# A change to a kernel

A Trainium2 kernel in raw Bass. Each change is traced through the code before it is run; then its result is given, and at the end why.

## The inputs

From the reference program:

~~~python
D_MODEL = 2048
BATCH = 1
SEQ = 256
DEPTH = 2
GRID_W = 64
CTX_LEN = 256
HD = 64
H_A = 8
D_A = H_A * HD
H_B = 12
HKV_B = 4
D_B = H_B * HD
KV_B = HKV_B * HD
H_C = 6
NOPE_C = 128
ROPE_DIM = 64
QK_C = NOPE_C + ROPE_DIM
V_C = 128
D_C = H_C * V_C
Q_LORA = 768
KV_LORA = 512
D_MIX = D_A + D_B + D_C
N_IN = 3 * D_A + D_B + 2 * KV_B + Q_LORA + KV_LORA + ROPE_DIM + D_MIX
NA_ROWS = 8
NA_COLS = 16
SW_WINDOW = 128
SW_BLOCK = 128
Q_BLOCK = 128
ROPE_BASE = 10000.0
ADA_SCALE = 0.5
EPS = 1e-6
NEG_INF = -1e30
DEPTH_2 = 1
N_META = 16
POOL_WIDTH = D_MODEL
POOL_WINDOWS = (2, 4, 8, 16)
N_POOL_GROUPS = len(POOL_WINDOWS)
POOL_GROUP = POOL_WIDTH // N_POOL_GROUPS
CONV_WIDTH = D_MODEL
CONV_K = 3
N_BRANCHES = 2
FFN_HIDDEN = ((8 * D_MODEL // 3 + 255) // 256) * 256
IN_PROJ_WIDTH = POOL_WIDTH + 3 * CONV_WIDTH + N_BRANCHES * D_MODEL
_drawn_inputs = setup_inputs
def setup_inputs(seed=0):
    out = dict(first_inputs(seed))
    for name, value in second_inputs(seed + 1).items():
        if name != "x":
            out[name + "_2"] = value
    return out
def setup_inputs(seed=0):
    import zlib
    import numpy as np
    out = dict(_drawn_inputs(seed))
    spreads = {}
    factors = {'norm_w': 8.0,
     'b_ada': 8.0,
     'qn_a': 8.0,
     'kn_a': 8.0,
     'rpb_a': 8.0,
     'qn_b': 8.0,
     'kn_b': 8.0,
     'sink_b': 8.0,
     'qa_norm': 8.0,
     'kva_norm': 8.0,
     'w_qb': 3.327,
     'qn_c': 8.0,
     'kn_c': 8.0,
     'norm_mix_g_2': 2.993,
     'b_gate_2': 8.0,
     'pool_scale_2': 47.021,
     'norm_ffn_g_2': 20.173,
     'norm_final_g_2': 7.772}
    for name, (base, spread) in spreads.items():
        noise = np.random.default_rng([zlib.crc32(name.encode()), seed]).standard_normal(out[name].shape)
        drawn = base * np.exp(spread * noise) if base else spread * noise
        out[name] = __import__('jax').numpy.asarray(drawn.astype(out[name].dtype))
    for name, factor in factors.items():
        out[name] = (out[name] * factor).astype(out[name].dtype)
    return out
~~~

## The kernel

This version passes the check below. Parts that the changes do not touch are left out, as marked.

~~~python
import concourse.bass as bass
import numpy as np
from concourse import mybir
F32 = mybir.dt.float32
F32R = mybir.dt.float32r
ALU = mybir.AluOpType
ACT = mybir.ActivationFunctionType
AXX = mybir.AxisListType.X
P = 128
D = 2048
DT = D // P
L = 256
DEPTH = 2
# ... lines 14 to 26 left out
NEG = -1e30
BIG = 3e38
CH = 1024
RAW = 4
# ... lines 31 to 37 stand in the diff
UNITS = (("B", 0), ("B", 1), ("C", 0), ("B", 2), ("B", 3), ("C", 1), ("B", 4), ("B", 5), ("A", 0), ("C", 2), ("A", 1),
         ("A", 2), ("A", 3))
def rows_of(kind, tile):
    return {"A": [tile], "B": [4 + tile], "C": [10 + 2 * tile, 11 + 2 * tile]}[kind]
Y_ORDER = [y for unit in UNITS for y in rows_of(*unit)]
def table(fields):
    at, out = 0, {}
# ... lines 45 to 48 left out
CONST, NCONST = table([
    ("ident", P), ("fold", HD), ("band", 5 * P), ("cols", GRID_W), ("cos", 2 * HD), ("sin", 2 * HD), ("mean", 1), ("sum4", 2),
    ("eps", 1)])
PARAM, NPARAM = table([
    ("b_ada", 2 * 48), ("norm_w", 2 * DT), ("qn_a", 2), ("kn_a", 2), ("qn_b", 2), ("kn_b", 2),
# ... lines 54 to 56 left out
class Sig:
    known = False
    def __init__(self, nc, name, step=1):
        self.sem, self.step, self.n, self.table = nc.alloc_semaphore(name), step, 0, {}
    def up(self, *keys):
        self.n += self.step
        for k in keys:
            self.table[k if isinstance(k, tuple) else (k,)] = self.n
        return self.sem, self.step
    def at(self, *key):
        return self.sem, self.table[key] if Sig.known else 0
    def last(self):
        return self.sem, self.n
class Quiet:
    def then_inc(self, sem, step):
        return self
    def wait_ge(self, sem, n):
        return self
# ... lines 75 to 78 left out
class Group:
    def __init__(self, kind, layer, index, kt, width, cols, n, x, pieces, source, ready=None):
        self.kind, self.layer, self.index, self.kt, self.width, self.cols = kind, layer, index, kt, width, cols
        self.n, self.x, self.pieces, self.source, self.ready = n, x, pieces, source, ready
        self.kpc = CH // width
        self.nch = -(-kt // self.kpc)
        self.base = self.before = self.after = self.id = None
X_KINDS = ("ckv", "cq0", "cq1", "kvb", "qb", "ka", "qa", "va", "wqb", "wkvb")
def cols_of(a, n, step=HD):
    return [(c, c + step) for c in range(a, a + n, step)]
def layer_groups(l):
    qa, ka, va = 0, 512, 1024
    qb, kb, vb = 1536, 2304, 2560
    cq, ckv, kpe, z = 2816, 3584, 4096, 4160
    nq = L if l else 2 * L
    tq, tk = nq // P, 4
    hb = [(qb + h * HD, qb + h * HD + HD) for h in B_ORDER]
# ... lines 96 to 109 stand in the diff
    for i in range(3):
        second.append(Group("wkvb", l, i, 4, 512, cols_of(512 * i, 512), 512, "ckv", tk + 2, "w_kvb",
                            "ckv" if i == 0 else None))
    for i in range(4):
        third.append(Group("wout", l, i, DT, 512, [(512 * i, 512 * i + 512)], nq, "y", 4, "w_out",
                           "y" if i == 0 else None))
    return first, second, third
def tail_groups():
# ... lines 118 to 120 left out
    for g in range(4):
        mix.append(Group("u", None, g, DT, 512, span(512 * g), L + WINDOWS[g], "hn", 4, "w_in_2", "hn_mix" if g == 0 else None))
    for j in range(4):
        mix.append(Group("gc", None, j, DT, 512, span(2 * D + 512 * j), L + 2, "hn", 1, "w_in_2"))
        if j == 0:
            for g in range(4):
                mix.append(Group("ya", None, g, 4, 512, [(0, 512)], L, "pooled", 1, "pool_w_2", "pooled"))
        mix.append(Group("v", None, j, DT, 512, span(3 * D + 512 * j), L + 2, "hn", 1, "w_in_2"))
        mix.append(Group("gb", None, j, DT, 512, span(D + 512 * j), L, "latent", 4, "w_in_2"))
    for j in range(4):
        mix.append(Group("ga", None, j, DT, 512, span(4 * D + 512 * j), L, "latent", 4, "w_in_2"))
        mix.append(Group("gbr", None, j, DT, 512, span(5 * D + 512 * j), L, "latent", 1, "w_in_2"))
        mix.append(Group("mix", None, j, DT, 512, span(512 * j), L, "conv", 4, "conv_out_w_2",
                         "conv" if j == 0 else None))
    for j in range(4):
        mix.append(Group("wo", None, j, DT, 512, span(512 * j), L, "mixed", 4, "w_o_2", "mixed" if j == 0 else None))
    for g in range(FT // 2):
        ffn.append(Group("ffn", None, g, DT, 512, [(256 * g, 256 * g + 256), (FFN + 256 * g, FFN + 256 * g + 256)], L,
# ... lines 139 to 144 left out
        self.kind, self.tile = UNITS[unit]
        self.layer, self.s, self.unit, self.stream, self.qt = layer, s, unit, stream, qt
        self.nk = 256 if stream else 512
        self.k0 = 256 if stream else 0
# ... lines 149 to 157 left out
class Plan:
    def __init__(self):
        self.steps, self.splits, self.groups, self.loads = [], [], [], []
        self.pending, self.turn, self.owner = [], 0, {0: None, 4: None}
        self.queue, self.at, self.left = [], 0, {}
    def add(self, *step):
        self.steps.append(step)
    def split(self):
        if self.at < len(self.queue):
            g, c = self.queue[self.at]
            self.at += 1
            m = len(self.splits)
            self.splits.append((g, c, len(self.loads)))
            self.loads.append((g, c))
            self.add("split", m)
    def enqueue(self, groups):
        for g in groups:
            g.id, g.m0 = len(self.groups), len(self.queue)
            self.groups.append(g)
            self.queue += [(g, c) for c in range(g.nch)]
    def gemm(self, groups):
        for _ in self.chunks(groups):
            pass
    def chunks(self, groups, made_before=0):
        for g in groups:
            g.base = 4 * self.turn
            self.turn ^= 1
            g.before, self.owner[g.base] = self.owner[g.base], g
        for g, after in zip(groups, groups[1:] + [None]):
            g.after, g.starts = None, True
            done = 0
            waiting, self.pending = self.pending, []
            made = made_before if g is groups[0] else 0
            for c in range(g.nch):
                if g.ready in ("h", "hn_mix", "hn_ffn", "cq", "y"):
                    upto = min(g.kt, 2 * c + 4)
                    for k in range(made, upto):
                        self.add("make", g, k)
                    made = upto
                if g.kind == "wqb" and (g.index == 1 or g.index == 2 and c == 0):
                    self.add("make_kv", g.layer, 3 * (g.index - 1) + c)
                while len(self.splits) < g.m0 + c + 1 + LEAD and self.at < len(self.queue):
                    self.split()
                if c == g.nch - 1 and after is not None and done == len(waiting):
                    g.after = after
                self.add("chunk", g, c)
                if g.kind in ("wout", "wo", "down") and g.index == 2 and c == 0:
                    self.add("sqrt_table")
                upto = -(-(c + 1) * len(waiting) // g.nch)
                for p in waiting[done:upto]:
                    self.add("evac", *p)
                done = upto
                yield c
            self.pending = [(g, p) for p in range(g.pieces)]
        for g in groups:
            if g.after is not None:
                g.after.starts = False
    def flush(self):
        for p in self.pending:
            self.add("evac", *p)
        self.pending = []
    def ada(self, g, c):
        self.add("ada", g, c, len(self.loads))
        self.loads.append(("ada", g, c))
def make_plan():
    pl = Plan()
    every = []
    layers = [layer_groups(l) for l in range(DEPTH)]
    mix, ffn = tail_groups()
    for first, second, third in layers:
        every += first + second + third
# ... lines 229 to 245 stand in the diff
            pl.add("ada_turn", full.pop())
    def ada_some(n):
        for _ in range(n):
# ... lines 249 to 259 stand in the diff
        pl.add("barrier", ("gemm", l))
        pl.left[l] = pl.owner
        pl.turn, pl.owner = 0, {0: None, 4: None}
        slots = slots_of(l)
        for s in range(len(slots)):
            if s:
                pl.add("score", l, slots, s)
            ada_turn()
            if s < len(ADA_PACE[l]):
                ada_some(ADA_PACE[l][s])
# ... lines 270 to 272 left out
            if s >= len(slots) - 3:
                pl.add("make", third[0], s - len(slots) + 3)
        chunks = pl.chunks(third, 3)
        for s in range(len(slots), len(slots) + 4):
            pl.add("att", l, slots, s)
            next(chunks)
# ... lines 279 to 284 stand in the diff
    pl.flush()
    pl.add("ffn")
    pl.gemm(ffn)
# ... lines 288 to 290 left out
def build(nc, d):
    pl = make_plan()
# ... lines 293 to 298 left out
    a_ev, v_ev, p_ev, e_ev = sig("a_ev"), sig("v_ev"), sig("p_ev"), sig("e_ev")
# ... lines 300 to 314 left out
        at = place[0]
# ... lines 316 to 323 left out
    param = own("param", [P, NPARAM])
    ada = own("ada", [P, 2 * 48, 2])
    amul = own("amul", [P, DT, 2])
# ... lines 327 to 343 left out
    HF = sb("hi_f", [P, DT, 512], F32, block)
# ... lines 345 to 354 left out
    SC = sb("scr", [P, 12, 512], F32, s_at)
# ... lines 356 to 379 left out
    SCALED = sb("scaled", [P, DT, L], F32, hn_at + 4 * N2 * 4)
    CV = sb("cv", [P, 4, N2 + 2], F32, block + 5 * NB)
    PS = nc.alloc_psum_tensor("ps", [P, 8, 512], F32)
# ... lines 383 to 413 left out
    def parts(g, k):
# ... lines 415 to 418 left out
        if g.x == "ckv":
# ... lines 420 to 427 left out
    def p_of(t, h):
        if t.s % 3 < 2:
            return PB[:, t.s % 3, h, 0:t.nk]
        return whi_f[:, idle_split[t.layer] % RING, 512 * h:512 * h + t.nk]
    idle_split = [next(g.m0 + LEAD for g in pl.groups if g.kind == "wout" and g.layer == l) for l in range(DEPTH)]
    def pt_of(t, h):
        if t.stream:
            return PTC[:, h, :, :]
        if t.layer and t.unit % 2:
# ... lines 437 to 446 stand in the diff
    def norm_tiles(l):
        return {"qa": (T_QA, wq[:, 4 * l:4 * l + 1]), "ka": (T_KA, Pm("kn_a", l)),
                "qb": (T_QB, wq[:, 4 * l + 1:4 * l + 2]), "cq1": (T_QB + 4, wq[:, 4 * l + 1:4 * l + 2]),
# ... lines 450 to 452 left out
    def squares_of(tag):
        if tag == "x":
            return SC[:, 5, :], [SC[:, 6, :], SC[:, 7, :]], 512, 5, DT
        if tag == 0:
            return SC[:, 5, :], [SC[:, 6, :], SC[:, 7, :]], 512, 3, DT - 4
# ... lines 458 to 468 left out
    def sync_engine(SP):
        SP.dma_start(param[:, :], d["param"]).then_inc(*param_in.up("in"))
        for n, what in enumerate(pl.loads):
            s = n % RAW
            if n >= RAW:
                was = pl.loads[n - RAW]
                if was[0] == "ada":
# ... lines 476 to 478 left out
            width = CH
            if what[0] != "ada":
                g, c = what
                width = min(g.kpc, g.kt - c * g.kpc) * g.width
            SP.dma_start(raw[:, s, 0:width], d["stream"][n][:, 0:width]).then_inc(*raw_in[s].up(n))
# ... lines 484 to 487 left out
            SP.wait_ge(*out_out[j].at("out"))
    def tensor_engine(PE):
        def ada_chunk(g, c, n):
# ... lines 491 to 496 stand in the diff
                PE.wait_ge(*v_ev.at("ada", g - 2 if g < ADA_FIRST else g - 1))
            for j in range(2):
                k = 2 * c + j
                t = 32 * (k % 4)
                mm = PE.matmul(PS[t:t + 32, ada_bank(g), :], cond[:, k, :], raw[:, n % RAW, 512 * j:512 * j + 512],
                               start=k < 4, stop=k >= 12, tile_position=(0, t))
            mm.then_inc(*ada_used.up((g, c)))
        def ada_turn(g):
            PE.wait_ge(*a_ev.at("arow", g))
            for m in range(4):
                mm = PE.matmul(PS[:, ada_bank(g), 2 * m:2 * m + 2], arow_of(g)[:, m * P:(m + 1) * P], C("sum4"),
                               start=True, stop=True)
            mm.then_inc(*e_ev.up(("ada", g)))
        def mean(tag, buf, first, last, *keys):
            n, bank = squares_of(tag)[2:4]
            for t, a, w in token_tiles(n):
                mm = PE.matmul(PS[0:w, bank, t:t + 1], buf[:, a:a + w], C("mean"), start=first and t == 0, stop=last,
# ... lines 514 to 522 left out
        def ready(g, k):
# ... lines 524 to 527 left out
            elif g.ready == "ckv":
# ... lines 529 to 539 left out
        def banks_left(g):
            for e in drains[g.kind]:
                PE.wait_ge(*{"a": a_ev, "v": v_ev, "p": p_ev}[e].at("free", g.id))
# ... lines 543 to 548 stand in the diff
            PE.wait_ge(*lo.at(g.id, c))
            if c == 0 and g.starts:
                banks_free(g)
            if c == 0 and g.kind == "wout" and g.index < 2:
                attention_left(g.layer, g.index)
            ks = range(c * g.kpc, min(g.kt, (c + 1) * g.kpc))
            for j, k in enumerate(ks):
                ready(g, k)
                if k == g.kt - 1 and g.after is not None:
                    banks_free(g.after)
                w0 = j * g.width
                xh, xl = parts(g, k)
                if g.kind in X_KINDS:
                    wh, wl = whi[:, s, w0:w0 + g.width], wlo[:, s, w0:w0 + g.width]
                    for t in range(g.n // P):
                        o = PS[:, g.base + t, 0:g.width]
                        xt = slice(P * t, P * t + P)
# ... lines 566 to 568 left out
                else:
                    for t in range(g.width // P):
                        o = PS[:, g.base + t, 0:g.n]
                        w = slice(w0 + t * P, w0 + t * P + P)
# ... lines 573 to 580 left out
        def evac(g, p):
# ... lines 582 to 589 left out
            elif g.kind in X_KINDS and g.kind != "va":
# ... lines 591 to 597 left out
                PE.wait_ge(*v_ev.at("made", *key))
# ... lines 599 to 610 left out
            elif g.kind in ("wout", "wo", "down"):
                tag = {"wout": l, "wo": "wo", "down": "down"}[g.kind]
                k = 4 * g.index + p
                acc, bufs, _, bank, npool = squares_of(tag)
# ... lines 615 to 623 left out
        def attention_left(l, half):
            slots = slots_of(l)
            last = len(slots) - 1
            if half == 0:
                PE.wait_ge(*maxed.at(l, last, 1))
            else:
                PE.wait_ge(*v_copied.at(l, last))
                PE.wait_ge(*a_copied.at(l, last))
                PE.wait_ge(*y_made.at(l, slots[last].unit, slots[last].stream))
                PE.wait_ge(*v_ev.at("ada", 19 if l == 0 else 23))
        def score(l, slots, s):
# ... lines 635 to 641 left out
            qs, ks = slice(t.q0, t.q0 + P), slice(t.k0, t.k0 + t.nk)
# ... lines 643 to 680 left out
        def att(l, slots, s):
            if s >= 4 and slots[s - 4].ends_stream:
                values(l, slots, s - 4)
            if 2 <= s < len(slots) + 2:
                t = slots[s - 2]
                for h in range(2):
# ... lines 687 to 689 left out
                    for kt in range(t.nk // P):
                        mm = PE.transpose(PS[:, 4 + h, kt * P:kt * P + P], p_of(t, h)[:, kt * P:kt * P + P], ident)
                    mm.then_inc(*turned.up((l, s - 2, h)))
        for st in pl.steps:
            if st[0] == "ada":
                ada_chunk(*st[1:])
            elif st[0] == "ada_turn":
                ada_turn(st[1])
            elif st[0] == "chunk":
                chunk(*st[1:])
            elif st[0] == "evac":
                evac(*st[1:])
# ... lines 702 to 705 left out
            elif st[0] == "mean":
                PE.wait_ge(*p_ev.at("sq", "x", DT - 1))
                PE.wait_ge(*const_in.at("in"))
# ... lines 709 to 719 stand in the diff
                PE.wait_ge(*v_ev.at("rstd", tag))
            elif st[0] == "final":
                rstd_rows("down")
# ... lines 723 to 729 left out
    def barrier(eng, name, at):
        for s in by_engine[name]:
            s.table["bar", at] = s.n
        for other, sigs in by_engine.items():
            if other != name and eng is not None:
# ... lines 735 to 740 left out
    first_last = [next(g for g in pl.groups if g.kind == "va" and g.layer == l) for l in range(DEPTH)]
    def scalar_engine(AC):
        def split(m):
            g, c, n = pl.splits[m]
            s, r = m % RING, n % RAW
            width = min(g.kpc, g.kt - c * g.kpc) * g.width
            AC.wait_ge(*raw_in[r].at(n))
            if m in idle_split:
                l = idle_split.index(m)
                AC.wait_ge(*turned.at(l, max(t.s for t in slots_of(l) if t.s % 3 == 2), 1))
            if m >= RING:
                was = pl.splits[m - RING]
                AC.wait_ge(*used.at(was[0].id, was[1]))
            AC.activation(whi[:, s, 0:width], raw[:, r, 0:width], ACT.Copy).then_inc(*hi.up((g.id, c)))
        def ada_row(g):
            AC.wait_ge(*ada_used.at(g, 7))
            if g:
                AC.wait_ge(*e_ev.at("ada", g - 1))
            AC.activation(arow_of(g), PS[:, ada_bank(g), :], ACT.Copy).then_inc(*a_ev.up(("arow", g)))
        def square(tag, k):
            acc, bufs, n, _, npool = squares_of(tag)
# ... lines 762 to 780 left out
        def make_h(l, k):
# ... lines 782 to 789 left out
            AC.wait_ge(*a_ev.last())
            if k == 0 and l:
                AC.wait_ge(*used.at("done", layer_last[l - 1].id))
            AC.activation(HH[:, k, :], SC[:, 3 + i, :], ACT.Copy).then_inc(*a_ev.up(("h", l, k)))
# ... lines 794 to 797 left out
        def evac(g, p):
# ... lines 799 to 801 left out
            if g.kind == "z":
# ... lines 803 to 805 left out
                AC.activation(SC[:, 8 + p, 0:g.n], PS[:, g.base + p, 0:g.n], ACT.Silu).then_inc(
# ... lines 807 to 870 left out
        def kpe(g, p):
            l = g.layer
            if p == 0:
                AC.activation(SC[:, 7, :], PS[:, g.base, :], ACT.Copy).then_inc(*a_ev.up(("kpt", l)))
                AC.wait_ge(*e_ev.at("kpt", l))
            t = p
            AC.activation(SC[:, 5, t * HD:(t + 1) * HD], PS[:, g.base, t * P:t * P + HD], ACT.Copy).then_inc(
# ... lines 878 to 882 left out
        def heads(g, p):
            l, nt = g.layer, g.n // P
            if p < nt:
# ... lines 886 to 905 left out
                elif g.kind == "wkvb":
# ... lines 907 to 910 left out
                    AC.activation(VC[:, t, 2 * P * g.index:2 * P * g.index + 2 * P].rearrange("p (h c) -> p h c", c=P),
                                  v[:, :, P:256], ACT.Copy, scale=rq[:, t, 2:3]).then_inc(*a_ev.up(("read", *key)))
                else:
                    AC.activation(sq, src, ACT.Square).then_inc(*a_ev.up(("sqh", *key), ("read", *key)))
                if g.kind not in ("ckv", "cq0"):
# ... lines 916 to 919 left out
                    AC.activation(ssq[:, j, 0:n], ssq[:, j, 0:n], ACT.Sqrt, bias=C("eps"), scale=1.0 / d_).then_inc(
# ... lines 921 to 958 left out
        def latent_roots(l):
            AC.wait_ge(*v_ev.at("rq_sum", l))
            AC.activation(rq[:, :, 0], rq[:, :, 0], ACT.Sqrt, bias=C("eps"), scale=1.0 / Q_LORA)
            AC.activation(rq[:, :, 2], rq[:, :, 2], ACT.Sqrt, bias=C("eps"), scale=1.0 / KV_LORA).then_inc(
                *a_ev.up(("rq_root", l)))
        def make_cq(l, k):
# ... lines 965 to 969 left out
            AC.activation(cq_parts(k)[0][:, 0:n], T[:, T_CQ + k, 0:n], ACT.Copy, scale=Pm("qa_norm", 6 * l + k)).then_inc(
                *a_ev.up(("cq", l, k)))
        def make_kv(l, k):
            AC.activation(ckv_parts(k)[0], T[:, T_CKV + k, :], ACT.Copy, scale=Pm("kva_norm", 4 * l + k)).then_inc(
                *a_ev.up(("ckv", l, k)))
        def make_y(l, j):
# ... lines 976 to 978 left out
            if j == DT - 1:
                AC.wait_ge(*e_ev.at("ada", 19 if l == 0 else 23))
            AC.wait_ge(*y_made.at(l, *unit_of(l, y)))
            AC.activation(HH[:, j, 0:n], y_rows(y)[:, 0:n], ACT.Copy).then_inc(*a_ev.up(("y_hi", l, j)))
        def score(l, slots, s):
            t = slots[s]
            st_ = stat[:, s % 4, :, :]
            for h in range(2):
                p_ = p_of(t, h)
                AC.wait_ge(*maxed.at(l, s, h))
                ins = AC.activation(p_, p_, ACT.Exp, bias=st_[:, 0, h:h + 1], scale=-1.0, accum_out=st_[:, 1, h:h + 1])
# ... lines 990 to 993 left out
        def att(l, slots, s):
            if 2 <= s < len(slots) + 2:
# ... lines 996 to 998 left out
                if prior is not None:
                    AC.wait_ge(*valued.at(l, prior, t.stream))
                AC.activation(pt_of(t, 1)[:, :, P * t.qt:P * t.qt + P],
                              PS[:, 5, 0:t.nk].rearrange("p (a b) -> p a b", b=P), ACT.Copy).then_inc(
                    *a_copied.up((l, s - 2)))
        for st in pl.steps:
            if st[0] == "start":
                AC.wait_ge(*param_in.at("in"))
                AC.wait_ge(*p_ev.at("cond0"))
                a0 = PARAM["cond"][0]
                AC.activation(cond[:, :, 0:2], param[:, a0:a0 + 2 * DT].rearrange("p (a b) -> p a b", b=2),
                              ACT.Silu).then_inc(*a_ev.up(("cond",)))
                AC.wait_ge(*const_in.at("in"))
                AC.wait_ge(*x_in.at("in"))
            elif st[0] == "split":
# ... lines 1014 to 1020 stand in the diff
            elif st[0] == "tail":
                root(1)
            elif st[0] == "ffn":
# ... lines 1024 to 1026 left out
            elif st[0] == "make":
# ... lines 1028 to 1040 left out
            elif st[0] == "evac":
                evac(*st[1:])
# ... lines 1043 to 1053 left out
    def unit_of(l, y):
        return next(u for u, unit in enumerate(UNITS) if y in rows_of(*unit)), 0 if l else 1
# ... lines 1056 to 1061 left out
    def vector_engine(VE):
        def mine(ins, *keys):
            return ins.then_inc(*v_ev.up(*keys))
        def split(m):
            g, c, n = pl.splits[m]
            s, r = m % RING, n % RAW
            width = min(g.kpc, g.kt - c * g.kpc) * g.width
            VE.wait_ge(*hi.at(g.id, c))
            if g.kind == "kpe":
                v = whi[:, s, 0:width].rearrange("p (a b) -> p a b", b=P)[:, :, HD:P]
                w_ = raw[:, r, 0:width].rearrange("p (a b) -> p a b", b=P)[:, :, HD:P]
                VE.tensor_tensor(v, w_, v.bitcast(F32), ALU.subtract).then_inc(*lo.up((g.id, c)))
                return
            VE.tensor_tensor(wlo[:, s, 0:width], raw[:, r, 0:width], whi[:, s, 0:width].bitcast(F32),
                             ALU.subtract).then_inc(*lo.up((g.id, c)))
        def ada_add(g):
# ... lines 1078 to 1086 stand in the diff
            n, bank = squares_of(tag)[2:4]
            VE.wait_ge(*a_ev.at("root", tag))
            full, rest = n // P, n % P
            ins = VE.reciprocal(ssq[:, 0, 0:full], ssq[:, 0, 0:full])
            if rest:
                ins = VE.reciprocal(ssq[0:rest, 0, full:full + 1], ssq[0:rest, 0, full:full + 1])
            ins.then_inc(*v_ev.up(("recip", tag)))
# ... lines 1094 to 1106 stand in the diff
            for t in range(2):
                c = slice(256 * t, 256 * t + 256)
                ins = VE.scalar_tensor_tensor(SC[:, 1 + k % 2, c], T[:, k, c], amul[:, k, t:t + 1], SC[:, 0, c],
# ... lines 1110 to 1118 stand in the diff
                *v_ev.up(("h", l, k)))
        def scaled_out(k):
            VE.tensor_scalar(SCALED[:, k, :], RES[:, k, META:], Pm("norm_final", k), None, ALU.mult).then_inc(*v_ev.up())
# ... lines 1122 to 1136 left out
        def evac(g, p):
# ... lines 1138 to 1142 left out
            elif g.kind == "wout":
# ... lines 1144 to 1146 left out
                for t in range(1 if l else 2):
                    c = slice(256 * t, 256 * t + 256)
# ... lines 1149 to 1152 left out
            elif g.kind in ("wo", "down"):
# ... lines 1154 to 1156 left out
                if g.kind == "down" and k < DT - 4:
                    VE.wait_ge(*v_ev.last())
                    scaled_out(k)
            elif g.kind == "u":
# ... lines 1161 to 1169 left out
                while step < w_:
# ... lines 1171 to 1174 left out
                    VE.wait_ge(*v_ev.last())
# ... lines 1176 to 1193 left out
            elif g.kind == "gb":
# ... lines 1195 to 1200 left out
                for tap in (1, 2):
                    VE.wait_ge(*v_ev.last())
                    VE.scalar_tensor_tensor(Y, CV[:, p, META - 2 + tap:N2 - 2 + tap], Pm("conv_w", DT * tap + k), Y,
                                            ALU.mult, ALU.add).then_inc(*v_ev.up())
                VE.wait_ge(*v_ev.last())
# ... lines 1206 to 1215 left out
            elif g.kind == "mix":
# ... lines 1217 to 1224 left out
                VE.wait_ge(*v_ev.last())
# ... lines 1226 to 1239 left out
        def heads(g, p):
            l, nt = g.layer, g.n // P
            if p < nt:
# ... lines 1243 to 1252 left out
                if g.kind in ("ckv", "cq0"):
                    VE.wait_ge(*a_ev.at("read", *key))
                    VE.tensor_copy(q, src).then_inc(*v_ev.up(("made", *key)))
                elif g.kind in heads_at:
# ... lines 1257 to 1264 left out
                    VE.wait_ge(*v_ev.last())
# ... lines 1266 to 1269 left out
                    if g.kind in rope_kind and lat:
# ... lines 1271 to 1273 left out
                        VE.wait_ge(*v_ev.last())
                        VE.tensor_tensor(q3, q3, r[:, 0:n * HD].rearrange("p (h c) -> p h c", c=HD), ALU.add).then_inc(
                            *v_ev.up(("made", *key)))
                else:
                    VE.wait_ge(*a_ev.at("sqh", *key))
                    if g.kind == "wqb":
# ... lines 1280 to 1283 left out
                        VE.wait_ge(*v_ev.last())
# ... lines 1285 to 1288 left out
                        VE.wait_ge(*v_ev.last())
                        VE.tensor_scalar(ssq[:, j, 2:4], ssq[:, j, 0:2], rq[:, t, 0:1], None, ALU.mult).then_inc(
                            *v_ev.up())
                        VE.wait_ge(*v_ev.last())
# ... lines 1293 to 1295 left out
                        if lat:
# ... lines 1297 to 1302 left out
                            VE.wait_ge(*v_ev.last())
# ... lines 1304 to 1310 left out
                    else:
                        VE.tensor_reduce(ssq[:, j, 0:2], sq[:, 0:256].rearrange("p (h c) -> p h c", c=P), AXX,
                                         ALU.add).then_inc(*v_ev.up())
                        VE.wait_ge(*v_ev.last())
# ... lines 1315 to 1318 left out
                        VE.wait_ge(*v_ev.last())
                        VE.tensor_scalar(ssq[:, j, 2:4], ssq[:, j, 0:2], rq[:, t, 2:3], None, ALU.mult).then_inc(
                            *v_ev.up())
                        VE.wait_ge(*v_ev.last())
# ... lines 1323 to 1339 left out
        def latent_norms(l):
# ... lines 1341 to 1344 left out
            VE.wait_ge(*v_ev.last())
            VE.tensor_tensor(rq[:, :, 1], rq[:, :, 0], rq[:, :, 0], ALU.mult).then_inc(*v_ev.up())
            VE.tensor_tensor(rq[:, :, 3], rq[:, :, 2], rq[:, :, 2], ALU.mult).then_inc(*v_ev.up())
            VE.wait_ge(*v_ev.last())
# ... lines 1349 to 1354 left out
        def make_kv(l, k):
            a, b = ckv_parts(k)
            VE.wait_ge(*a_ev.at("ckv", l, k))
# ... lines 1358 to 1366 left out
        def score(l, slots, s):
            t = slots[s]
            for h in range(2):
# ... lines 1370 to 1375 left out
                first = nsink[:, i:i + 1] if t.kind == "B" else BIG
                VE.tensor_tensor_reduce(p_of(t, h), PS[:, 2 * (s % 2) + h, 0:t.nk], mask_of(t, h), -1.0, first, ALU.add,
                                        ALU.min, stat[:, s % 4, 0, h:h + 1]).then_inc(*maxed.up((l, s, h)))
        def att(l, slots, s):
            if 1 <= s <= len(slots):
# ... lines 1381 to 1383 left out
                if t.kind == "B":
                    VE.tensor_tensor(st_[:, 1, :], st_[:, 1, :], st_[:, 3, :], ALU.add).then_inc(*v_ev.up())
                    VE.wait_ge(*v_ev.last())
                VE.reciprocal(st_[:, 2, :], st_[:, 1, :]).then_inc(*v_ev.up())
                VE.wait_ge(*v_ev.last())
# ... lines 1389 to 1391 left out
            if 2 <= s < len(slots) + 2:
# ... lines 1393 to 1395 left out
                if prior is not None:
                    VE.wait_ge(*valued.at(l, prior, t.stream))
                VE.tensor_copy(pt_of(t, 0)[:, :, P * t.qt:P * t.qt + P],
                               PS[:, 4, 0:t.nk].rearrange("p (a b) -> p a b", b=P)).then_inc(*v_copied.up((l, s - 2)))
            t = finished(slots, s)
            if t is not None:
                VE.wait_ge(*valued.at(l, t.unit, t.stream))
                ys = rows_of(t.kind, t.tile)
                n = slice(256 * t.stream, 256 * t.stream + 256) if t.kind == "C" else slice(0, L if l else 2 * L)
# ... lines 1405 to 1411 left out
        for st in pl.steps:
            if st[0] == "start":
                VE.wait_ge(*param_in.at("in"))
                for l in range(DEPTH):
                    for j, (name, scale) in enumerate((("qn_a", HD ** -0.5), ("qn_b", HD ** -0.5),
                                                       ("qn_n", QK_C ** -0.5), ("qn_r", QK_C ** -0.5))):
                        VE.tensor_scalar(wq[:, 4 * l + j:4 * l + j + 1], Pm(name, l), float(scale), None, ALU.mult)
                s0 = PARAM["sink"][0]
                VE.tensor_scalar(nsink[:, :], param[:, s0:s0 + 2 * H_B], -1.0, None, ALU.mult).then_inc(*v_ev.up(("wq",)))
                VE.wait_ge(*v_ev.last())
                VE.wait_ge(*const_in.at("in"))
            elif st[0] == "split":
                split(st[1])
# ... lines 1425 to 1431 stand in the diff
                rstd("wo", T2[:, 1, :])
            elif st[0] == "make":
                g, k = st[1:]
# ... lines 1435 to 1444 left out
            elif st[0] == "evac":
                evac(*st[1:])
# ... lines 1447 to 1454 left out
            elif st[0] == "final":
# ... lines 1456 to 1458 left out
                VE.wait_ge(*v_ev.last())
                rstd("down", T4[:, 1, :])
# ... lines 1461 to 1464 left out
    layer_last = [None] * DEPTH
# ... lines 1466 to 1468 left out
    def pool_engine(PO):
        def square(tag, k):
            acc, bufs, n, _, npool = squares_of(tag)
            if 1 <= k < npool:
                PO.wait_ge(*a_ev.at("sq", tag, k))
                if k > 1:
                    PO.wait_ge(*p_ev.last())
# ... lines 1476 to 1478 left out
        def make_rope(l):
# ... lines 1480 to 1483 left out
            PO.wait_ge(*p_ev.last())
            for kind, scale in ((0, HD ** -0.5), (2, QK_C ** -0.5)):
                v = rope[:, kind, :, :]
                PO.tensor_scalar(v, v, float(scale), None, ALU.mult).then_inc(*p_ev.up(("rope", l)))
            PO.wait_ge(*p_ev.last())
        def swap(dst, src, n, kind, t, *keys):
            w_ = rope[:, kind, 1, t * HD:(t + 1) * HD].rearrange("p (b c) -> p b c", c=32)
            PO.wait_ge(*p_ev.last())
# ... lines 1492 to 1522 left out
        def kpe(g, t):
# ... lines 1524 to 1532 left out
            PO.wait_ge(*p_ev.last())
# ... lines 1534 to 1545 left out
        def mask_bias(l, t):
            PO.wait_ge(*bias_in[t].at(l))
            v = bias[t][:, 0:8, :].rearrange("p a (b c) -> p (a b) c", c=GRID_W)
            PO.tensor_tensor(v, v, C("cols").unsqueeze(1).to_broadcast([P, 4 * H_A, GRID_W]), ALU.add).then_inc(
                *p_ev.up(("bias", l, t)))
        for st in pl.steps:
# ... lines 1552 to 1560 left out
            elif st[0] == "evac":
                g, p = st[1:]
                if g.kind == "z":
                    i = 4 * g.index + p
                    PO.wait_ge(*a_ev.at("z", g.layer, i))
                    PO.dma_start(d["z"][i][:, 0:g.n], SC[:, 8 + p, 0:g.n]).then_inc(*z_out[p].up((g.layer, g.index)))
# ... lines 1567 to 1588 left out
            elif st[0] == "attended":
                l, slots = st[1:]
                last = slots[-1]
                PO.wait_ge(*valued.at(l, last.unit, last.stream))
# ... lines 1593 to 1599 left out
                else:
                    PO.wait_ge(*y_made.at(l, last.unit, last.stream))
# ... lines 1602 to 1619 left out
def constants():
# ... lines 1621 to 1636 left out
    put("cols", np.where((kc >= start) & (kc < start + NA_COLS), 0.0, NEG).astype(np.float32))
# ... lines 1638 to 1646 left out
    put("mean", np.full((P, 1), 1 / D, np.float32))
# ... lines 1648 to 1653 left out
def pack(inputs):
# ... lines 1655 to 1657 left out
    y_rows = list(range(512)) + [512 + h * HD + e for h in B_ORDER for e in range(HD)] + list(range(1280, 2048))
    y_rows = [r for y in Y_ORDER for r in y_rows[y * P:y * P + P]]
    w_out = f["w_out"][:, y_rows, :]
# ... lines 1661 to 1668 stand in the diff
            if g.layer is not None:
                w = w[g.layer]
            if g.source == "pool_w_2":
                w = w[g.index]
            k0, nk, cols, width = c * g.kpc, min(g.kpc, g.kt - c * g.kpc), g.cols, g.width
        blk = w[k0 * P:(k0 + nk) * P].reshape(nk, P, -1)
        dst = stream[n, :, :nk * width].reshape(P, nk, width)
        at = 0
        for a, b in cols:
# ... lines 1678 to 1680 left out
    def put(name, v):
        a, b = PARAM[name]
        par[:, a:b] = v
    def cols(v):
        return v.reshape(-1, P).T
    put("b_ada", cols(f["b_ada"]))
    put("norm_w", cols(f["norm_w"]))
    for n in ("qn_a", "kn_a", "qn_b", "kn_b"):
        put(n, np.tile(f[n].T, (2, 1)))
    put("qa_norm", cols(f["qa_norm"]))
    put("kva_norm", cols(f["kva_norm"]))
# ... lines 1692 to 1697 left out
    put("norm_mix", cols(f["norm_mix_g_2"]))
# ... lines 1699 to 1739 left out
~~~

## The check

Each version is built for the chip and then run in the instruction-level simulator with its race detector on. The run must end, and the outputs must be finite and agree with the reference within bounds. A version can fail by a data race, a semaphore race, a deadlock, NaN or inf, wrong values, a read of memory that it has not written, or a refusal by the build. The simulator fills memory that was never written with NaN and refuses most reads of bytes that still belong to an earlier tile.

## Change 1, to the kernel above

~~~diff
--- before.py
+++ after.py
@@ -31,7 +31,9 @@
 RING = 3
 LEAD = 2
 ADA_FIRST = 8
-ADA_PACE = ([8, 0] + [4, 2, 2, 0] * 11, [8, 0] + [2, 2, 2, 2, 0, 0] * 3)
+ADA_ORDER = [0, 4, 1, 5, 2, 6, 3, 7] + list(range(8, 24))
+ADA_BETWEEN = 20
+ADA_PACE = ([8, 0] + [4, 2, 2, 0] * 11, [8, 0] + [2, 2, 2, 2, 0, 0] * 2)
 B_ORDER = [h for g in (0, 6) for a in range(g, g + 3) for h in (a, a + 3)]
 T_QB, T_KB, T_VB, T_QA, T_KA, T_VA, T_CQ, T_CKV = 0, 6, 8, 10, 14, 18, 22, 28
 T_QN = 22
@@ -96,14 +98,16 @@
     zc = cols_of(z, 512) + [(z + 512 + h * HD, z + 512 + h * HD + HD) for h in B_ORDER] + cols_of(z + 1280, 768)
     first, second, third = [], [], []
     for i in range(4):
-        first.append(Group("z", l, i, DT, 512, zc[8 * i:8 * i + 8], nq, "h", 4, "w_in", "h" if i == 0 else None))
+        first.append(Group("z", l, i, DT, 512, zc[8 * i:8 * i + 8], nq, "h", 4, "w_in", "h" if i == 0 and l == 0 else None))
     first.append(Group("kpe", l, 0, DT, P, [(kpe, kpe + HD)] * 2, 512, "h", 4, "w_in"))
     for kind, cols, tt in (("ckv", cols_of(ckv, 512), tk), ("cq0", cols_of(cq, 512), tq),
                            ("cq1", cols_of(cq + 512, 256) + hb[8:], tq),
                            ("kvb", cols_of(kb, 256) + cols_of(vb, 256), tk), ("qb", hb[:8], tq),
                            ("ka", cols_of(ka, 512), tk), ("qa", cols_of(qa, 512), tq),
                            ("va", cols_of(va, 512), tk)):
-        first.append(Group(kind, l, 0, DT, 512, cols, P * tt, "h", tt + 2, "w_in"))
+        first.append(Group(kind, l, 0, DT, 512, cols, P * tt, "h", tt + 2, "w_in", "h" if l and kind == "ckv" else None))
+    if l:
+        first.insert(0, first.pop(5))
     for i in range(3):
         c = [(h * QK_C + a, h * QK_C + a + HD) for h in (2 * i, 2 * i + 1) for a in range(0, QK_C, HD)]
         second.append(Group("wqb", l, i, 6, 384, c, nq, "cq", tq + 2, "w_qb", "cq" if i == 0 else None))
@@ -229,17 +233,32 @@
     every += mix + ffn
     pl.enqueue(every)
     pl.add("start")
-    for g in range(ADA_FIRST):
+    opening = layers[0][0]
+    chunks = pl.chunks(opening, DT)
+    for i in range(ADA_FIRST):
         for c in range(8):
-            pl.ada(g, c)
-            if c == 3 and g:
-                pl.add("ada_turn", g - 1)
-            if c % 4 == 3:
-                pl.add("square", "x", (g * 8 + c) // 4)
-    pl.add("mean", "x")
+            pl.ada(i, c)
+            if c == 7:
+                pl.add("ada_row", i)
+            if i < 2:
+                pl.add("square", "x", 8 * i + c)
+            if i == 2 and c == 2:
+                pl.add("mean", "x")
+                pl.add("layer", 0)
+            if c == 3 and i:
+                pl.add("ada_turn", i - 1)
+                if i % 2 == 0:
+                    pl.add("scale", 0, i // 2 - 1)
+            if c >= 4 and i and i % 2 == 0:
+                pl.add("make", opening[0], 2 * i - 4 + c - 4)
+            if i % 2 and i > 1 and (c == 1 or c == 5 and i < 7):
+                next(chunks)
     pl.add("ada_turn", ADA_FIRST - 1)
-    for _ in range(LEAD):
-        pl.split()
+    pl.add("scale", 0, 3)
+    for k in range(12, DT):
+        pl.add("make", opening[0], k)
+    for _ in chunks:
+        pass
     nada, full = [ADA_FIRST * 8], []
     def ada_turn():
         if full:
@@ -249,11 +268,21 @@
             g, c = divmod(nada[0], 8)
             pl.ada(g, c)
             nada[0] += 1
-            if c == 7:
+            if c == 7 and g != ADA_BETWEEN:
+                pl.add("ada_row", g)
                 full.append(g)
     for l, (first, second, third) in enumerate(layers):
-        pl.add("layer", l)
-        pl.gemm(first)
+        if l:
+            pl.add("layer", l)
+            ada_some(4)
+            pl.add("scale", l, None)
+            chunks = pl.chunks(first)
+            next(chunks)
+            pl.add("ada_row", ADA_BETWEEN)
+            next(chunks)
+            pl.add("ada_turn", ADA_BETWEEN)
+            for _ in chunks:
+                pass
         pl.add("rq", l)
         pl.gemm(second)
         pl.flush()
@@ -279,6 +308,11 @@
         pl.add("attended", l, slots)
         for _ in chunks:
             pass
+        if l == 0:
+            for n, p in zip((2, 1, 1, 0), pl.pending):
+                pl.add("evac", *p)
+                ada_some(n)
+            pl.pending = []
         pl.flush()
     pl.add("tail")
     pl.gemm(mix)
@@ -437,10 +471,10 @@
             return T[:, T_QA:T_QA + 4, 256:512] if h else T[:, T_QB:T_QB + 4, 256:512]
         return PT0[:, h, :, :]
     def arow_of(g):
-        return SC[:, 11, :] if g < ADA_FIRST else HF[:, 15, :]
-    ada_opens = {8: 0, 20: 1}
+        return SC[:, 11, :] if g < ADA_FIRST or g == ADA_BETWEEN else HF[:, 15, :]
+    ada_opens = {8: 0, 21: 1}
     def ada_bank(g):
-        return 6 + g % 2 if g < ADA_FIRST else 7
+        return 6 + g % 2 if g < ADA_FIRST else 4 if g == ADA_BETWEEN else 7
     drains = {"z": "a", "kpe": "a", "ckv": "av", "cq0": "av", "cq1": "av", "kvb": "av", "qb": "av", "ka": "av",
               "qa": "av", "va": "a", "wqb": "av", "wkvb": "av", "wout": "v", "u": "a", "gc": "a", "ya": "v", "v": "v",
               "gb": "v", "ga": "a", "gbr": "a", "mix": "v", "wo": "v", "ffn": "av", "down": "v"}
@@ -491,6 +525,8 @@
             PE.wait_ge(*raw_in[n % RAW].at(n))
             if g == 0 and c == 0:
                 PE.wait_ge(*a_ev.at("cond"))
+            if c == 0 and g == ADA_BETWEEN:
+                PE.wait_ge(*v_ev.at("x", 0, 12))
             if c == 0 and g in ada_opens:
                 banks_left(pl.left[ada_opens[g]][4])
             if c == 0 and g >= (2 if g < ADA_FIRST else ADA_FIRST + 1):
@@ -543,6 +579,11 @@
         def banks_free(g):
             if g.before is not None:
                 banks_left(g.before)
+            if g is pl.groups[1]:
+                PE.wait_ge(*v_ev.at("ada", ADA_FIRST - 1))
+                PE.wait_ge(*v_ev.at("rstd", "x"))
+            if g.before is layer_last[0]:
+                PE.wait_ge(*v_ev.at("ada", ADA_BETWEEN))
         def chunk(g, c):
             m = g.m0 + c
             s = m % RING
@@ -709,11 +750,8 @@
                 mean("x", squares_of("x")[0], True, True, ("msq", "x", DT - 1))
             elif st[0] == "layer":
                 rstd_rows("x" if st[1] == 0 else 0)
-                if st[1] == 0:
-                    PE.wait_ge(*v_ev.at("ada", ADA_FIRST - 1))
-                    PE.wait_ge(*v_ev.at("rstd", "x"))
-                else:
-                    PE.wait_ge(*v_ev.at("rstd", 0))
+            elif st[0] == "scale" and st[1] == 1:
+                PE.wait_ge(*v_ev.at("rstd", 0))
             elif st[0] in ("tail", "ffn"):
                 tag = 1 if st[0] == "tail" else "wo"
                 rstd_rows(tag)
@@ -1014,7 +1052,7 @@
                 split(st[1])
             elif st[0] == "square":
                 square("x", st[2])
-            elif st[0] == "ada" and st[2] == 7:
+            elif st[0] == "ada_row":
                 ada_row(st[1])
             elif st[0] == "layer":
                 root("x" if st[1] == 0 else 0)
@@ -1078,9 +1116,10 @@
             VE.wait_ge(*e_ev.at("ada", g))
             if g == 0:
                 VE.wait_ge(*param_in.at("in"))
-            a0 = PARAM["b_ada"][0] + 4 * g
+            m = 4 * ADA_ORDER[g]
+            a0 = PARAM["b_ada"][0] + m
             for t in range(2):
-                ins = VE.tensor_tensor(ada[:, 4 * g:4 * g + 4, t], PS[:, ada_bank(g), t:8:2], param[:, a0:a0 + 4],
+                ins = VE.tensor_tensor(ada[:, m:m + 4, t], PS[:, ada_bank(g), t:8:2], param[:, a0:a0 + 4],
                                        ALU.add)
             ins.then_inc(*v_ev.up(("ada", g)))
         def rstd(tag, dst):
@@ -1094,13 +1133,14 @@
             VE.wait_ge(*e_ev.at("rows", tag))
             VE.tensor_copy(dst[:, 0:n], PS[:, bank, 0:n]).then_inc(*v_ev.up(("rstd", tag)))
             VE.wait_ge(*v_ev.last())
-        def layer_scale(l):
-            nw = param[:, PARAM["norm_w"][0] + DT * l:PARAM["norm_w"][0] + DT * (l + 1)]
-            VE.wait_ge(*v_ev.at("ada", 7 if l == 0 else 19))
+        def layer_scale(l, pair):
+            VE.wait_ge(*v_ev.at("ada", 2 * pair + 1 if l == 0 else 19))
+            ks = slice(4 * pair, 4 * pair + 4) if l == 0 else slice(0, DT)
+            m, n = 48 * l + DT, PARAM["norm_w"][0] + DT * l
             for t in range(2):
-                VE.scalar_tensor_tensor(amul[:, :, t], ada[:, 48 * l + DT:48 * l + 2 * DT, t], 1.0, nw, ALU.add,
-                                        ALU.mult).then_inc(*v_ev.up(("amul", l)))
-            rstd("x" if l == 0 else 0, SC[:, 0, :])
+                VE.scalar_tensor_tensor(amul[:, ks, t], ada[:, m + ks.start:m + ks.stop, t], 1.0,
+                                        param[:, n + ks.start:n + ks.stop], ALU.add, ALU.mult).then_inc(*v_ev.up())
+            VE.wait_ge(*v_ev.last())
         def scaled(l, k):
             if k >= 2:
                 VE.wait_ge(*a_ev.at("hb", l, k - 2))
@@ -1110,9 +1150,10 @@
                                               ALU.mult, ALU.mult)
             ins.then_inc(*v_ev.up(("xs", l, k)))
         def make_h(l, k):
-            if k == 0:
-                scaled(l, 0)
-            if k + 1 < DT:
+            alone = 4 if l == 0 else DT
+            if k % alone == 0:
+                scaled(l, k)
+            if (k + 1) % alone:
                 scaled(l, k + 1)
             VE.wait_ge(*a_ev.at("h", l, k))
             VE.tensor_tensor(HL[:, k, :], SC[:, 3 + k % 2, :], HH[:, k, :].bitcast(F32), ALU.subtract).then_inc(
@@ -1425,7 +1466,9 @@
             elif st[0] == "ada_turn":
                 ada_add(st[1])
             elif st[0] == "layer":
-                layer_scale(st[1])
+                rstd("x" if st[1] == 0 else 0, SC[:, 0, :])
+            elif st[0] == "scale":
+                layer_scale(*st[1:])
             elif st[0] == "tail":
                 rstd(1, T2[:, 1, :])
             elif st[0] == "ffn":
@@ -1661,8 +1704,9 @@
     for n, what in enumerate(loads):
         if what[0] == "ada":
             g, c = what[1:]
-            w = f["w_ada"][g // 12]
-            k0, nk, cols, width = 2 * c, 2, [(g % 12 * 512, g % 12 * 512 + 512)], 512
+            a = ADA_ORDER[g]
+            w = f["w_ada"][a // 12]
+            k0, nk, cols, width = 2 * c, 2, [(a % 12 * 512, a % 12 * 512 + 512)], 512
         else:
             g, c = what
             w = w_out if g.source == "w_out" else f[g.source]
~~~

### Trace

1. The hunks in diff order.
- Constants: `ADA_ORDER` permutes modulation blocks, `ADA_BETWEEN = 20` marks one block, and layer 1's pace loses one period.
- `layer_groups`: in layer 1, `ckv` moves to the front and takes ready "h".
- `make_plan` opening: ada chunks, squares, scales, makes and z chunks are interleaved.
- Ada tail and layer loop: block 20 is spread over the layer boundary.
- After attention: the pending wout pieces are evacuated with ada chunks between them.
- `arow_of`, `ada_opens`, `ada_bank`: block 20 uses SC 11 and bank 4.
- PE: a new wait on ("x",0,12), waits inside `banks_free`, and "scale" replacing a layer wait.
- ACT: `ada_row` becomes its own step.
- DVE: the bias index is permuted, `layer_scale` works per quarter, and `make_h` stops its lookahead at quarters.
- `pack`: weight columns follow `ADA_ORDER`.

2. Does the permutation agree on both sides? `pack` takes `a = ADA_ORDER[g]` and DVE writes `ada[:, m:m + 4, t]` with `m = 4 * ADA_ORDER[g]`. For g=1 both give block 4, so m=16, the first scale quarter. For g=6,7 the blocks are 3 and 7. Blocks 8 to 23 are the identity, so the waits on 19 and 23 keep their meaning. The bias slice uses the same m.

3. Does the chunk count close? The opening issues 64 chunks. Layer 0's pace gives 8 + 11·8 = 96, reaching 160, which is blocks 8 to 19. The boundary issues 2+1+1+0 = 4, then `ada_some(4)`, reaching 168, which is block 20. Layer 1's pace is 8 + 2·8 = 24, reaching 192 = 24·8. Block 20's c==7 skips both the row and `full`, and the layer loop adds them explicitly. Every block therefore gets exactly one row and one turn, provided enough slots follow. Thirteen units give at least 26 slots, and layer 1's pace ends at entry 14. Layer 0's 46 entries need four query tiles per unit; 256 latent and 256 context tokens in tiles of 128 give 52 slots.

4. Is each h tile made before its z chunk in the opening? At i=2, c=4..7 makes k=0..3; i=4 makes 4..7; i=6 makes 8..11; the rest follow block 7's turn. `next(chunks)` fires at i=3 (c=1,5), i=5 (c=1,5) and i=7 (c=1), giving z0 chunks 0 to 4 with k up to 9. Chunk 2 at i=5 needs k=4,5, and chunk 4 at i=7 needs 8,9. All are earlier in the plan. `made_before=DT` suppresses duplicates in z0.

5. Can `scale` read ada entries that are not written? Pair 0 is added at i=2, c=3, just after `ada_turn` 1, and waits on `2 * pair + 1` = 1. It reads ada rows 16..19 (block 4, g=1). The shift rows 0..3 (g=0) precede that on the same counter. Pair 3 waits on 7, after turn 7. The closing `VE.wait_ge(*v_ev.last())` covers amul's read-after-write on DVE, which the Trainium skill's page on VectorE says the DRAIN does not make safe.

6. Does DVE run ahead into unscaled tiles? With `alone = 4`, k=3 gives (3+1)%4 = 0, so no scaled(4). At k=4, `scaled(l, 4)` runs, waiting on hb 2. Each tile is produced once. For layer 1, alone=16 restores the old pattern. The `("amul", l)` key is gone; no printed line waits on it, but lines 782 to 789 are left out.

7. PSUM banks in the opening: z0 has base 0 and writes banks 0 to 3 while ada uses 6 and 7 and the x mean uses 5. z1, base 4, is `pl.groups[1]`. `banks_free` there waits on ada 7 and rstd "x". It runs at z0's last k, since `done == len(waiting)` is 0 == 0 and sets `g.after`. Turn 7 is issued on PE before the remaining z0 chunks, so the wait looks only backwards.

8. SC 11 in the opening: `arow_of(7)` is SC 11 and z evacuation writes `SC[:, 8 + p, ...]`, so p=3 hits it. z0's final matmul follows the wait on ada 7, which follows PE's read. An evacuation of z0 needs that completion. The overwrite is ordered.

9. Bank 4 at the boundary: bases restart at 0 after the barrier, so wout 0..3 take 0,4,0,4 and wout 3 holds banks 4 to 7. Piece 0 is k=12, bank 4. The plan adds evac p=0, then block 20's chunks 0 and 1, and PE waits on `("x", 0, 12)` first. If that key marks DVE's reading write, bank 4 is free; lines 1149 to 1152, which name it, are left out. Later pieces read banks 5, 6, 7, so no pair shares a bank.

10. Who next takes bank 4? Turn is back at 0, so `ckv` takes base 0 and z0 base 4. z0's `before` is wout 3, matched by `g.before is layer_last[0]` if that name holds the last wout group. The wait is on ada 20. It comes in `ckv`'s chunk 7, while the row is added after chunk 0 and the turn after chunk 1. So PE has already issued turn 20, and no cycle forms.

11. Bank 3 carries layer 0's mean and rows; `ckv` writes banks 0 to 3. The "scale" branch makes PE wait on `("rstd", 0)` before any `ckv` chunk. The four ada chunks before that wait touch bank 4 only.

12. SC 11 for block 20: the ACT writer waits on `ada_used` 20,7 and on turn 19. Previous holders of these bytes include layer 0's z copies and attention overlays. ACT has passed `y_made` for every unit in `make_y`, and PE passed `attention_left`. Layer 1's z0 evacuation, the next writer, follows ada 20 through step 10. HF 15, the usual row buffer, is taken by layer 1's h only later in the plan. Blocks 21 to 23 return to HF 15 inside attention, with `ada_opens` now at 21.

13. Does moving `ckv` first break its evacuation? Its last matmul needs every h tile, so scratch used by `make_h` is finished when its pieces run. Its destinations, T 28..31, lie outside the x tiles 0..15 that `scaled` reads. z0's evacuation comes after the `ckv` transposes in PE order, and matmuls complete in program order per the TensorE page of the Trainium skill. Whether `heads` waits on an earlier z or kpe signal is in left-out lines 886 to 905 and 1243 to 1252. Whether "make" dispatches on `ready` or on kind is also unseen; `chunks` itself uses `ready`.

14. Is the raw ring still acyclic? Loads are numbered in plan order. Split m needs chunk m-3, and before chunk m0+c splits reach m0+c+2, needing chunk m0+c-1, already earlier. Ada chunks are consumed by PE in plan order and SP waits on `ada_used`. All waits point to earlier steps.

15. Nothing printed fails. The riskiest new access is block 20's use of bank 4 and SC 11 between layers, closed by `PE.wait_ge(*v_ev.at("ada", ADA_BETWEEN))` ahead of z0 and by ("x",0,12) ahead of the first chunk. The remaining risk is `ckv`'s new place meeting an unseen wait, which would show as a deadlock, or unseen scratch reuse, which would show as a race. The forecast is a pass.

Verdict before the run: it passes the check (chance of passing: 75 in 100).

### Result

The version read memory that it had not written, or went out of bounds.

~~~text
RuntimeError: Attempt to read data for sbuf tensor sb_amul_52 (id: 9) accessed memory that's uninitialized
~~~

## Trying a fix

The message names a read of `amul` at bytes no instruction has written. The opening calls `pl.chunks(opening, DT)`, so `made` starts at 16. At chunk 0 `upto` is min(16, 4) = 4, `range(16, 4)` is empty, and then `made = upto` lowers `made` to 4. Chunk 1, drawn at i=3, c=5, has `upto` 6 and adds "make" for k=4 and 5. Only `scale` 0 has run, filling `amul` 0 to 3; `scale` 1 follows at i=4. `make_h(0, 4)` then calls `scaled(0, 4)`, which reads `amul[:, 4, ...]`. The change's `made_before` of `DT` set this off; the older call passes 3, below 4. One repair is to stop `made` from falling. Mending the counter also removes the later duplicate makes, whereas moving scales would keep them.

~~~diff
--- before.py
+++ after.py
@@ -198,5 +198,5 @@
                     for k in range(made, upto):
                         self.add("make", g, k)
-                    made = upto
+                    made = max(made, upto)
                 if g.kind == "wqb" and (g.index == 1 or g.index == 2 and c == 0):
                     self.add("make_kv", g.layer, 3 * (g.index - 1) + c)
~~~

With `made` held at 16, z0's chunks add no makes, and every h tile of layer 0 comes once from the opening's explicit steps, each after its quarter's `scale`. Callers with 0 or 3 made before keep their sequences, since `upto` never falls below those counts. The patch adds no wait or storage. The weight against it is what the early stop hid: block 20's use of bank 4 and `SC[:, 11, :]`, and `ckv` meeting left-out waits in its new place. Chance of passing: 77 in 100.

The patched version passed the check.

The run confirms that holding `made` at 16 is enough; its message gave no tile, so tile 4 as the first bad read rests on the plan's order, and the patched version was not run on a chip. The patch cures the fault by removing the premature makes; it adds no wait and gives up no part of the change. Block 20 and the new place of `ckv` passed with the rest, but no run tested those hunks alone.

## Why change 1 failed

The rule is that a "make" must follow the `scale` of its quarter in the plan, because the Vector engine takes both in that order and bytes never written must not be read. It comes from the change itself, which split one scaling of the layer into four and passed `DT` as `made_before` to a count that `made = upto` then lowered. Before it, the layer's `gemm` began only after the whole `amul` was written, and its count began at 0.

A chip would read stale bytes there. Tiles 4 and 5 are made again at i=4, before chunk 2 uses them, so the effect on the output is unclear (not run). The repeated `up` keys may also hang it: likely, not run.

The trace in hindsight. Step 4 went wrong. It closed with "`made_before=DT` suppresses duplicates in z0", which holds only for c=0. The first two trips of `for k in range(made, upto):` were not run by hand, though the lines of `chunks` are printed and the diff leaves them unchanged.

Step 5 asked whether `scale` reads unwritten ada, but did not ask whether every `make` follows its `scale`. Tiles 8 and 9 would have broken that order too, at i=5, c=5, before pair 2. Step 6's "Each tile is produced once" is false for the same reason: tiles 4 to 15 are all made twice. Step 14's "All waits point to earlier steps" did not consider that a repeated key makes `at` return the later count.

Step 15's "Nothing printed fails" is false too, since the printed `made = upto` fails. The risks it names (bank 4, SC 11, `ckv`'s place) are not the one that failed, and the patched version passed with all three in it.

To carry over. When a change passes a new starting value to a generator that keeps a running count, run the count through at least two trips, and check that an assignment such as `made = upto` cannot lower it and emit work ahead of its inputs.
